# A change to a kernel

A Trainium2 kernel in raw Bass for eight cores. Each change is traced through the code before it is run; then its result is given, and at the end why.

## The inputs

From the reference program:

~~~python
D_MODEL = 1024
BATCH = 8
SEQ = 2048
DEPTH = 2
DEC_BATCH = 128
DEC_SEQ = 4
PAST_LEN = 16384
PAGE_SIZE = 128
HEAD_DIM = 64
W_A = 3 * D_MODEL // 8
W_B = 3 * D_MODEL // 8
W_C = D_MODEL // 4
A_HEADS = W_A // HEAD_DIM
B_HEADS = W_B // HEAD_DIM
C_HEADS = W_C // HEAD_DIM
MIX_WIDTH = W_A + W_B + W_C
A_KERNEL = 31
B_KERNEL = 3
CHUNK = 128
EPS = 1e-6
SPLIT_SIZES = (W_A, W_A, W_A, W_B, W_B, W_B, W_B, W_C, W_C, W_C)
IN_WIDTH = sum(SPLIT_SIZES)
kernel_name = "hybrid_conformer_shortconv_chunkmlp_step"
def setup_inputs(seed: int = 0) -> dict:
    key = jax.random.key(seed)
    ks = jax.random.split(key, 20)
    f32 = jnp.float32
    nrm = lambda k, s: jax.random.normal(k, s, f32)
    return {
        "x_prompt": nrm(ks[0], (BATCH, SEQ, D_MODEL)),
        "x_sample": nrm(ks[1], (DEC_BATCH, DEC_SEQ, D_MODEL)),
        "state_a_conv": 0.5 * nrm(ks[2], (DEPTH, DEC_BATCH, A_KERNEL - 1, W_A)),
        "state_b_conv": 0.5 * nrm(ks[3], (DEPTH, DEC_BATCH, B_KERNEL - 1, W_B)),
        "norm_g": 1.0 + 0.05 * nrm(ks[4], (DEPTH, D_MODEL)),
        "w_in": nrm(ks[5], (DEPTH, D_MODEL, IN_WIDTH)) * D_MODEL ** -0.5,
        "a_conv_w": nrm(ks[6], (DEPTH, A_KERNEL, W_A)) * A_KERNEL ** -0.5,
        "a_conv_b": 0.02 * nrm(ks[7], (DEPTH, W_A)),
        "a_ln_g": 1.0 + 0.05 * nrm(ks[8], (DEPTH, W_A)),
        "a_ln_b": 0.02 * nrm(ks[9], (DEPTH, W_A)),
        "b_conv_w": nrm(ks[10], (DEPTH, B_KERNEL, W_B)) * B_KERNEL ** -0.5,
        "c_ln_g": 1.0 + 0.05 * nrm(ks[11], (DEPTH, W_C)),
        "c_ln_b": 0.02 * nrm(ks[12], (DEPTH, W_C)),
        "c_ws": nrm(ks[13], (DEPTH, C_HEADS, CHUNK, CHUNK)) * CHUNK ** -0.5,
        "c_bs": 1.0 + 0.1 * nrm(ks[14], (DEPTH, C_HEADS, CHUNK)),
        "w_out": nrm(ks[15], (DEPTH, MIX_WIDTH, D_MODEL)) * MIX_WIDTH ** -0.5,
        "final_g": 1.0 + 0.05 * nrm(ks[16], (D_MODEL,)),
    }
~~~

## The kernel

This version passes the check below. Parts that the changes do not touch are left out, as marked.

~~~python
import numpy as np
from contextlib import ExitStack
import concourse.bass as bass
import concourse.mybir as mybir
from concourse.bass_utils import run_bass_kernel_spmd
F32 = mybir.dt.float32
BF16 = mybir.dt.bfloat16
AF = mybir.ActivationFunctionType
ALU = mybir.AluOpType
NCORES = 8
D = 1024
INW = 3456
NCT = INW // 128
WA = 384
WC = 256
DEPTH = 2
SEQ = 2048
NSEG = 16
DSEQ = 4
NS = NSEG * DSEQ
KA = 31
KB = 3
NB = 512
NBLK = SEQ // NB
NT = NB // 128
EPS = 1e-6
CT_AV, CT_AG, CT_AZ = 0, 3, 6
CT_BH, CT_BB, CT_BC, CT_BZ = 9, 12, 15, 18
CT_CU, CT_CV, CT_CZ = 21, 23, 25
GROUPS = [(CT_AV, 3), (CT_AG, 3), (CT_CV, 2), (CT_BH, 3), (CT_BC, 3), (CT_BB, 3), (CT_BZ, 3), (CT_CU, 2),
          (CT_CZ, 2), (CT_AZ, 3)]
STAGED = GROUPS[:5]
AW = NB + 32
SW = 36
SFLAT = NSEG * SW
A4W = SFLAT
SBLK = (2, 1)
PH = (False, True)
HX = (KA - 1) // 2
EW = AW // 2
class Op:
    __slots__ = ("eng", "fn", "deps", "multi", "dma", "idx", "sig", "prewait")
    def __init__(self, eng, fn, multi, dma, idx):
        self.eng, self.fn, self.multi, self.dma, self.idx = eng, fn, multi, dma, idx
        self.deps = set()
        self.sig = None
        self.prewait = None
class Sched:
    COMPUTE = ("pe", "act", "dve", "pool")
    MAXV = 4000
    NDMA = {"sp": 40, "pool": 24, "act": 8}
    def __init__(self):
        self.ops = []
        self.lastw = {}
        self.rd = {}
    def add(self, eng, fn, reads=(), writes=(), multi=False, dma=False):
        op = Op(eng, fn, multi, dma, len(self.ops))
        psr = [k for k in reads if isinstance(k, tuple) and k[0] == "psb"]
        if psr:
            reads = [k for k in reads if not (isinstance(k, tuple) and k[0] == "psb")]
            writes = list(writes) + psr
        for k in reads:
            w = self.lastw.get(k)
            if w is not None:
                op.deps.add(w)
        for k in writes:
            w = self.lastw.get(k)
            if w is not None:
                op.deps.add(w)
            op.deps.update(self.rd.get(k, ()))
        for k in reads:
            self.rd.setdefault(k, []).append(op.idx)
        for k in writes:
            self.lastw[k] = op.idx
            self.rd[k] = []
        op.deps.discard(op.idx)
        self.ops.append(op)
        return op
    def emit(self, nc, stack, block):
# ... lines 80 to 101 left out
        def getsem(name):
            if name not in sems:
                sems[name] = stack.enter_context(nc.semaphore(name))
            return sems[name]
# ... lines 106 to 166 left out
def build_program():
    nc = bass.Bass("TRN2", target_bir_lowering=False)
    S = Sched()
    def din(name, shape):
        return nc.dram_tensor(name, shape, F32, kind="ExternalInput").ap()
    def dout(name, shape):
        return nc.dram_tensor(name, shape, F32, kind="ExternalOutput").ap()
# ... lines 174 to 177 left out
    st_bt = din("st_bt", [DEPTH, 128, 3 * NSEG * 2])
    gn = din("gn", [DEPTH + 1, D])
    gc = din("gc", [128, 8])
    w_in = din("w_in", [DEPTH, NCT, 128, 1024])
# ... lines 182 to 195 left out
    sa_n = dout("sa_n", [DEPTH, 128, 3 * NS])
    sb_n = dout("sb_n", [DEPTH, 128, 3 * NSEG * 2])
    sv_s = dout("sv_s", [DEPTH, NS, WC])
    w1s = nc.dram_tensor("w1s", [NCT, 128, 1024], BF16).ap()
    xs = nc.dram_tensor("xs", [SEQ, D], F32).ap()
    hs = nc.dram_tensor("hs", [SEQ + NS, D], BF16).ap()
    ad4 = nc.dram_tensor("ad4", [2, 32, 12, AW], BF16).ap()
    ad4s = nc.dram_tensor("ad4s", [32, 12, SFLAT], BF16).ap()
    adx = nc.dram_tensor("adx", [2, 3, 2, 128, EW], BF16).ap()
    ads = nc.dram_tensor("ads", [3, 2, 128, SFLAT // 2], BF16).ap()
    cbd = nc.dram_tensor("cbd", [2, 3, 2, 128, NB // 2], F32).ap()
    csd = nc.dram_tensor("csd", [3, 2, 128, NS // 2], F32).ap()
    lns = nc.dram_tensor("lns", [2, 2, NT, 128], F32).ap()
    stack = ExitStack()
    with stack:
        def sb(name, shape, dt=F32):
            return stack.enter_context(nc.sbuf_tensor(name, shape, dt))
# ... lines 213 to 216 left out
        h_tm = sb("h_tm", [128, NH, D], BF16)
        h_fm = [sb("h_fm%d" % i, [128, 8, NB], BF16) for i in range(2)]
        h_fs = sb("h_fs", [128, 8, NS], BF16)
        mix = sb("mix", [128, 8, NB], BF16)
        mix_s = sb("mix_s", [128, 8, NS], BF16)
        A4 = sb("A4", [128, 12, A4W], BF16)
        A4f = A4[:].rearrange("p g t -> p (g t)")
        A4p = A4f[:, 0:12 * AW].rearrange("p (g t) -> p g t", t=AW)
        A8 = A4f[:, 0:24 * EW].rearrange("p (g t) -> p g t", t=EW)
        A8s = A4f.rearrange("p (g t) -> p g t", g=24)
        W4 = sb("W4", [128, 12, 8, 32], BF16)
        W8 = W4[:].rearrange("p b m c -> p (b m c)").rearrange("p (g s c) -> p g s c", g=24, s=4)
        a_ext = sb("a_ext", [128, 3, AW], BF16)
        aph = a_ext[:].rearrange("p c (f x) -> p c f x", f=2)
        a_s = sb("a_s", [128, 3 * SFLAT], BF16)
        asph = a_s[:].rearrange("p (f n) -> p f n", f=2)
        z_ext = sb("z_ext", [128, 3, NB + 2], BF16)
        z_s = sb("z_s", [128, 3 * NSEG * 6], BF16)
        t1 = sb("t1", [128, N1, NB])
        bb = sb("bb", [128, 3, NB])
        tC = sb("tC", [128, 2, NB])
        cb = sb("cb", [128, 3, NB])
        cbh = sb("cbh", [128, 3, NB], BF16)
        sq = sb("sq", [128, 3, NB], BF16)
        mvb = sb("mvb", [128, 2, NB])
        lnr = sb("lnr", [128, 2, 128])
        vn_bf = sb("vn_bf", [128, NT, WC], BF16)
        g_a = sb("g_a", [128, D])
        g_b = sb("g_b", [128, D])
        id_bf = sb("id_bf", [128, 128], BF16)
# ... lines 247 to 282 left out
        NBANK = 8
        pb = [stack.enter_context(nc.psum_tensor("pb%d" % i, [128, 512], F32)) for i in range(NBANK)]
        ring = {"bank": 0, "x": 0, "h": 0, "t": 0, "c": 0}
        span = {"bank": NBANK}
        SB = NBANK - 1
        def turn(name, n):
            v = ring[name]
            ring[name] = (v + 1) % n
            return v
        def bank():
            v = ring["bank"] % span["bank"]
            ring["bank"] = v + 1
            return v
        def pk(b):
            return ("psb", b)
        def act(out, in_, fn, reads, writes, **kw):
            S.add("act", lambda e: e.activation(out=out, in_=in_, func=fn, **kw), reads=reads, writes=writes)
        def tt(out, a, b, op, reads, writes, eng="dve"):
            S.add(eng, lambda e: e.tensor_tensor(out=out, in0=a, in1=b, op=op), reads=reads, writes=writes)
        def ts(out, a, s1, s2, op0, op1, reads, writes, eng="dve"):
            if op1 is None:
                S.add(eng, lambda e: e.tensor_scalar(out, a, s1, None, op0), reads=reads, writes=writes)
            else:
                S.add(eng, lambda e: e.tensor_scalar(out, a, s1, s2, op0, op1), reads=reads, writes=writes)
        def stt(out, a, s, b, op0, op1, reads, writes):
            S.add("dve", lambda e: e.scalar_tensor_tensor(out=out, in0=a, scalar=s, in1=b, op0=op0, op1=op1),
                  reads=reads, writes=writes)
        def dma(q, out, in_, reads, writes):
            S.add(q, lambda e: e.dma_start(out=out, in_=in_), reads=reads, writes=writes, dma=True)
        def mm(out, lhsT, rhs, start, stop, reads, writes, **kw):
            S.add("pe", lambda e: e.matmul(out, lhsT, rhs, start=start, stop=stop, **kw), reads=reads, writes=writes)
        def v4(ap):
            return ap.rearrange("p (g i) -> p g i", i=DSEQ)
        def load_win(l, c0, n):
            staged = l == 1 and (c0, n) in STAGED
            src = (w1s if staged else w_in[l])[c0:c0 + n].rearrange("c p e -> p c e")
            dma("pool", w_in_sb[:, c0:c0 + n].rearrange("p c k e -> p c (k e)"), src,
                [("w1s", c) for c in range(c0, c0 + n)] if staged else [], [("win", c) for c in range(c0, c0 + n)])
        def load_wout(l, hf, after=()):
            dma("pool", w_out_sb[:, :, hf * 512:(hf + 1) * 512], w_out[l][:, :, hf * 512:(hf + 1) * 512], list(after),
                [("wout", hf)])
        def prestage(i, after):
            c0, n = STAGED[i]
            dma("pool", w1s[c0:c0 + n].rearrange("c p e -> p c e"), w_in[1, c0:c0 + n].rearrange("c p e -> p c e"),
                after, [("w1s", c) for c in range(c0, c0 + n)])
        def x_load(src, rows, q, reads=()):
            i = turn("x", NX)
            dma(q, xr[0:rows, i, :], src, list(reads), [("xr", i)])
            return i
# ... lines 332 to 342 left out
        def h_scale(i, rows, c, g, gk):
            ht = turn("h", NH)
            stt(h_tm[0:rows, ht, :], xr[0:rows, i, :], rs[0:rows, c:c + 1], g[0:rows, :], ALU.mult, ALU.mult,
                [("xr", i), ("rs", c), gk], [("htm", ht)])
            return ht
        def h_first(i, rows):
            return h_scale(i, rows, rms(i, rows), g_a, "g_a")
        def h_turn(ht, rows=128):
            bk = bank()
            view = pb[bk][:].bitcast(BF16).rearrange("p (k t) -> p k t", t=128)
            for k in range(8):
                S.add("pe", lambda e, k=k: e.transpose(view[:, k, 0:rows], h_tm[0:rows, ht, k * 128:(k + 1) * 128],
                                                       id_bf[0:rows, 0:rows]),
                      reads=[("htm", ht), "id_bf"], writes=[pk(bk)])
            return bk, view
        def h_out(turned, par, j, split):
            bk, view = turned
            dst = h_fm[par][:, :, j * 128:(j + 1) * 128]
            if not split:
                act(dst, view, AF.Copy, [pk(bk)], [("hfm", par, j), ("hfm", par, j, 1)])
                return
            act(dst[:, 0:4], view[:, 0:4], AF.Copy, [pk(bk)], [("hfm", par, j)])
            S.add("dve", lambda e: e.tensor_copy(dst[:, 4:8], view[:, 4:8]), reads=[pk(bk)], writes=[("hfm", par, j, 1)])
        def h_load(b):
            S.add("sp", lambda e: e.dma_start_transpose(out=h_fm[b % 2][:, :, :], in_=hs[b * NB:(b + 1) * NB, :]),
                  reads=[("hs", b * NT + j) for j in range(NT)], writes=hkeys(b), dma=True)
        def h_load_s():
            S.add("sp", lambda e: e.dma_start_transpose(out=h_fs[:, :, :], in_=hs[SEQ:SEQ + NS, :]),
                  reads=[("hs", 16)], writes=["hfs"], dma=True)
        def hkeys(b):
            return [("hfm", b % 2, j) for j in range(NT)] + [("hfm", b % 2, j, 1) for j in range(NT)]
        def proj(ct, b):
            bk = bank()
            for k in range(8):
                mm(pb[bk][:, :], w_in_sb[:, ct, k, :], h_fm[b % 2][:, k, :], k == 0, k == 7,
                   [("win", ct)] + hkeys(b), [pk(bk)])
            return bk
        def proj_s(ct, bk, off):
            for k in range(8):
                mm(pb[bk][:, off:off + NS], w_in_sb[:, ct, k, :], h_fs[:, k, :], k == 0, k == 7,
                   [("win", ct), "hfs"], [pk(bk)])
        def fill_a4(b):
            d = ad4[b % 2]
            for q in range(4):
                dma("sp", d.rearrange("k (c q) t -> q k c t", q=4)[q], a_ext[32 * q:32 * q + 32, :, :],
                    [("aext", c) for c in range(3)], [("ad4", b % 2, q)])
            n = 12 * AW - 3
            for j in range(4):
                dma("sp", A4f[32 * j:32 * j + 32, 0:n], d.rearrange("k g t -> k (g t)")[:, j:j + n],
                    [("ad4", b % 2, q) for q in range(4)], [("a4", q, j) for q in range(4)])
        def fq(ap):
            return ap.rearrange("p (q f) -> p f q", f=2)
        def store_a8(c, b):
            dma("sp", adx[b % 2, c].rearrange("f p x -> p f x"), aph[:, c], [("aext", c)], [("adx", b % 2, c)])
        def load_a8(src, w, keys):
            n = 8 * w - 3
            for f in range(2):
                sv = src[:, f].rearrange("c (k g) x -> k c (g x)", g=8)
                for i in range(4):
                    dst = A4f[64 * f + 16 * i:64 * f + 16 * i + 16, 0:24 * w].rearrange("p (c n) -> p c n", c=3)
                    dma("sp", dst[:, :, 0:n], sv[:, :, i:i + n], keys(f), [("a8", f, i)])
        def fill_a8(b):
            load_a8(adx[b % 2], EW, lambda f: [("adx", b % 2, c) for c in range(3)])
        def fill_a8_s():
            for f in range(2):
                dma("sp", ads[:, f].rearrange("c p n -> p c n"), asph[:, f].rearrange("p (c n) -> p c n", c=3),
                    ["as"], [("ads", f)])
            load_a8(ads, SFLAT // 2, lambda f: [("ads", f)])
        def copy_a4(i):
            q, j = divmod(i, 4)
            av = A4p.rearrange("p (c q) t -> p c q t", q=4)
            n = NB + 28
            dst, src = av[32 * j:32 * j + 32, :, q, 0:n], a_ext[32 * q:32 * q + 32, :, j:j + n]
            keys = [("aext", c) for c in range(3)]
            if i % 3:
                act(dst, src, AF.Copy, keys, [("a4", q, j)])
            else:
                S.add("dve", lambda e: e.tensor_copy(dst, src), reads=keys, writes=[("a4", q, j)])
        def fill_a4_s():
            for q in range(4):
                dma("sp", ad4s.rearrange("k (c q) t -> q k c t", q=4)[q],
                    a_s[32 * q:32 * q + 32, :].rearrange("p (c t) -> p c t", c=3), ["as"], [("ad4s", q)])
            n = 12 * SFLAT - 3
            for j in range(4):
                dma("sp", A4f[32 * j:32 * j + 32, 0:n], ad4s.rearrange("k g t -> k (g t)")[:, j:j + n],
                    [("ad4s", q) for q in range(4)], [("a4", q, j) for q in range(4)])
        def glu(c, l, bv, bg):
            t = turn("t", N1)
            act(t1[:, t, :], pb[bg][:, :], AF.Tanh, [pk(bg)], [("t1", t)], scale=0.5)
            if PH[l]:
                stt(aph[:, c, :, HX:HX + NB // 2], fq(t1[:, t, :]), 1.0, fq(pb[bv][:, :]), ALU.add, ALU.mult,
                    [("t1", t), pk(bv)], [("aext", c)])
                return t
            stt(a_ext[:, c, KA - 1:KA - 1 + NB], t1[:, t, :], 1.0, pb[bv][:, :], ALU.add, ALU.mult,
                [("t1", t), pk(bv)], [("aext", c)])
            return t
        def avg(l, b, smp, hook):
            sbk = SB
            for c in range(3):
                bv = proj(CT_AV + c, b)
                if smp:
                    proj_s(CT_AV + c, sbk, c * NS)
                bg = proj(CT_AG + c, b)
                if smp:
                    proj_s(CT_AG + c, sbk, 192 + c * NS)
                t = glu(c, l, bv, bg)
                if PH[l]:
                    store_a8(c, b)
                if b == NBLK - 1:
                    stt(a32p[:, c, :], t1[:, t, NB - KA + 1:NB], 1.0, pb[bv][:, NB - KA + 1:NB], ALU.add, ALU.mult,
                        [("t1", t), pk(bv)], ["a32p"])
                hook(c)
            if PH[l]:
                fill_a8(b)
            else:
                fill_a4(b)
            if b == NBLK - 1:
                ts(a32p[:], a32p[:], 0.5, None, ALU.mult, None, ["a32p"], ["a32p"])
                dma("sp", sa_p[l], a32p[:].rearrange("p c k -> p (c k)"), ["a32p"], [("sa_p", l)])
            if smp:
                act(th_s[:], pb[sbk][:, 192:384], AF.Tanh, [pk(sbk)], ["th_s"], scale=0.5)
                if PH[l]:
                    for f in range(2):
                        stt(asph[:, f].rearrange("p (g x) -> p g x", x=SW // 2)[:, :, HX:HX + 2], v4(th_s[:])[:, :, f::2], 1.0,
                            v4(pb[sbk][:, 0:192])[:, :, f::2], ALU.add, ALU.mult, ["th_s", pk(sbk)], ["as"])
                else:
                    asg = a_s[:].rearrange("p (g r) -> p g r", r=SW)[:, :, KA - 1:KA - 1 + DSEQ]
                    stt(asg, v4(th_s[:]), 1.0, v4(pb[sbk][:, 0:192]), ALU.add, ALU.mult, ["th_s", pk(sbk)], ["as"])
                stt(cb_s[:], th_s[:], 1.0, pb[sbk][:, 0:192], ALU.add, ALU.mult, ["th_s", pk(sbk)], ["cb_s"])
                ts(cb_s[:], cb_s[:], 0.5, None, ALU.mult, None, ["cb_s"], ["cb_s"])
                dma("sp", sa_n[l], cb_s[:], ["cb_s"], [("sa_n", l)])
        def cv(l, b, smp):
            bks = [bank(), bank()]
            wv = [w_in_sb[:, CT_CV:CT_CV + 2, k, :] for k in range(8)]
            wk = [("win", CT_CV), ("win", CT_CV + 1)]
            for j in range(NT):
                bk, off = bks[j // 2], (j % 2) * WC
# ... lines 480 to 484 left out
                S.add("dve", lambda e, bk=bk, off=off, j=j: e.bn_stats(st6[:, j, :], pb[bk][:, off:off + WC]),
                      reads=[pk(bk)], writes=[("st6", j)])
                S.add("dve", lambda e, j=j: e.bn_aggr(mv[:, j, :], st6[:, j, :]), reads=[("st6", j)], writes=["mv"])
            ts(rsc[:], mv[:, :, 1], 1.0, EPS, ALU.mult, ALU.add, ["mv"], ["rsc"], eng="pool")
            tt(rsc[:], rsc[:], nhalf[:, 0:NT], ALU.pow, ["rsc", "nhalf"], ["rsc"], eng="pool")
            if smp:
                sbk = bank()
                for k in range(8):
                    mm(pb[sbk][0:NS, 0:WC].rearrange("p (a e) -> p a e", a=2), h_fs[:, k, :], wv[k], k == 0, k == 7,
                       wk + ["hfs"], [pk(sbk)])
                S.add("dve", lambda e: e.bn_stats(st6_s[:], pb[sbk][0:NS, 0:WC]), reads=[pk(sbk)], writes=["st6_s"])
                S.add("dve", lambda e: e.bn_aggr(mv_s[:], st6_s[:]), reads=["st6_s"], writes=["mv_s"])
                ts(rsc_s[:], mv_s[:, 1:2], 1.0, EPS, ALU.mult, ALU.add, ["mv_s"], ["rsc_s"], eng="pool")
# ... lines 498 to 511 left out
                tt(ncv_s[:], ncv_s[:], tC[0:64, 0, WC:2 * WC], ALU.add, ["ncv_s", ("tC", 0)], ["ncv_s"])
                dma("sp", sv_s[l], ncv_s[:], ["ncv_s"], [("sv_s", l)])
        def bhc(l, b, smp, norm, hook):
            sbk = SB
            for c in range(3):
                bh_ = proj(CT_BH + c, b)
                if smp:
                    proj_s(CT_BH + c, sbk, c * NS)
                bc_ = proj(CT_BC + c, b)
                if smp:
                    proj_s(CT_BC + c, sbk, 192 + c * NS)
                t = turn("t", N1)
                act(t1[:, t, :], pb[bh_][:, :], AF.Copy, [pk(bh_)], [("t1", t)])
                if c == 0:
                    norm()
                else:
                    zconv(l, c - 1)
                hook(c)
                tt(z_ext[:, c, 2:2 + NB], pb[bc_][:, :], t1[:, t, :], ALU.mult, [("t1", t), pk(bc_)], [("zext", c)])
                if b == NBLK - 1:
                    tt(z32p[:, c, :], pb[bc_][:, NB - 2:NB], t1[:, t, NB - 2:NB], ALU.mult, [("t1", t), pk(bc_)], ["z32p"])
            if b == NBLK - 1:
                dma("sp", sb_p[l], z32p[:].rearrange("p c k -> p (c k)"), ["z32p"], [("sb_p", l)])
            if smp:
                act(th_s[:], pb[sbk][:, 0:192], AF.Copy, [pk(sbk)], ["th_s"])
                zg = z_s[:].rearrange("p (g r) -> p g r", r=6)[:, :, 2:6]
                tt(zg, v4(pb[sbk][:, 192:384]), v4(th_s[:]), ALU.mult, ["th_s", pk(sbk)], ["zs"])
                tt(tC_s[:, 0:96].rearrange("p (g i) -> p g i", i=2), v4(pb[sbk][:, 192:384])[:, :, 2:4], v4(th_s[:])[:, :, 2:4],
                   ALU.mult, ["th_s", pk(sbk)], ["tC_s"])
                dma("sp", sb_n[l], tC_s[:, 0:96], ["tC_s"], [("sb_n", l)])
        def zconv(l, c):
            ts(bb[:, c, :], z_ext[:, c, 0:NB], colsA[:, l, c, 3:4], None, ALU.mult, None, [("zext", c), "colsA"],
               [("bb", c)])
            for k in (1, 2):
                stt(bb[:, c, :], z_ext[:, c, k:k + NB], colsA[:, l, c, 3 + k:4 + k], bb[:, c, :], ALU.mult, ALU.add,
                    [("zext", c), "colsA", ("bb", c)], [("bb", c)])
        def zconv_end(l, smp):
            S.add("dve", lambda e: e.tensor_copy(z_ext[:, :, 0:2], z_ext[:, :, NB:NB + 2]),
                  reads=[("zext", c) for c in range(3)], writes=[("zext", c) for c in range(3)])
            if smp:
                zv = z_s[:].rearrange("p (c g r) -> p c g r", c=3, r=6)
                bv = bb_s[:].rearrange("p (c g i) -> p c g i", c=3, i=DSEQ)
# ... lines 554 to 620 left out
        def shift_a(l):
            if PH[l]:
                av = a_ext[:].rearrange("p c (f x) -> p (c f) x", f=2)
                S.add("dve", lambda e: e.tensor_copy(av[:, :, 0:HX], av[:, :, NB // 2:NB // 2 + HX]),
                      reads=[("aext", c) for c in range(3)], writes=[("aext", c) for c in range(3)])
                return
            S.add("dve", lambda e: e.tensor_copy(a_ext[:, :, 0:KA - 1], a_ext[:, :, NB:NB + KA - 1]),
                  reads=[("aext", c) for c in range(3)], writes=[("aext", c) for c in range(3)])
        def bbz(l, b, c):
            b1, b2 = proj(CT_BB + c, b), proj(CT_BZ + c, b)
            return b1, b2
        def bbz_ew(c, b1, b2):
            t = turn("t", N1)
            act(t1[:, t, :], pb[b2][:, :], AF.Silu, [pk(b2)], [("t1", t)])
            tt(bb[:, c, :], pb[b1][:, :], bb[:, c, :], ALU.mult, [pk(b1), ("bb", c)], [("bb", c)])
            tt(mix[:, 3 + c, :], bb[:, c, :], t1[:, t, :], ALU.mult, [("bb", c), ("t1", t)], [("mix", 3 + c)])
        def bbz_s():
            sbk = SB
            for c in range(3):
                proj_s(CT_BB + c, sbk, c * NS)
                proj_s(CT_BZ + c, sbk, 192 + c * NS)
            act(th_s[:], pb[sbk][:, 192:384], AF.Silu, [pk(sbk)], ["th_s"])
            tt(bb_s[:], pb[sbk][:, 0:192], bb_s[:], ALU.mult, [pk(sbk), "bb_s"], ["bb_s"])
            tt(mix_s[:, 3:6, :].rearrange("p c t -> p (c t)"), bb_s[:], th_s[:], ALU.mult, ["bb_s", "th_s"], ["mixB_s"])
        def ln_rows(bk):
            for o, src, nm in ((0, cbh, "cbh"), (128, sq, "sq")):
                for c in range(3):
                    for j in range(NT):
                        mm(pb[bk][32 * j:32 * j + 32, o:o + 128], ones_bf[:, 0:32], src[:, c, j * 128:(j + 1) * 128],
                           c == 0, c == 2, ["ones_bf", (nm, c)], [pk(bk)], tile_position=(0, 32 * j))
# ... lines 651 to 658 left out
        def ln_mean(psm, psq, mean, var, bk, km, kv):
            act(mean, psm, AF.Copy, [pk(bk)], [km], scale=1.0 / WA)
            tt(var, mean, mean, ALU.mult, [km], [kv])
            stt(var, psq, 1.0 / WA, var, ALU.mult, ALU.subtract, [pk(bk), kv], [kv])
        def ln_rstd(var, kv):
            act(var, var, AF.Sqrt, [kv, "eps"], [kv], bias=eps_col[:, :], scale=1.0)
            S.add("dve", lambda e: e.reciprocal(var, var), reads=[kv], writes=[kv])
        def ln_spread(l, b):
            if PH[l]:
                dst = lns[b % 2].rearrange("a j t -> a (j t)").rearrange("a (f j t) -> f j a t", f=2, j=4)
                for f in range(2):
                    dma("sp", dst[f], lnr[16 * f:128:32, :, 0:64], ["lnm", "lnv"], [("lns", b % 2, f)])
            else:
                src = lnr[0:128:32]
                dma("sp", lns[b % 2].rearrange("a j t -> j a t"), src, ["lnm", "lnv"], [("lns", b % 2, f) for f in range(2)])
            dma("sp", mvb[:].rearrange("p a t -> p (a t)"), bass.AP(lns.tensor, (b % 2) * 2 * NB, [[0, 128], [1, 2 * NB]]),
                [("lns", b % 2, f) for f in range(2)], ["mvb"])
        def ln_apply(l, c):
            tt(cb[:, c, :], cb[:, c, :], mvb[:, 0, :], ALU.subtract, [("cb", c), "mvb"], [("cb", c)])
            tt(cb[:, c, :], cb[:, c, :], mvb[:, 1, :], ALU.mult, [("cb", c), "mvb"], [("cb", c)])
            act(cb[:, c, :], cb[:, c, :], AF.Silu, [("cb", c), "colsA"], [("cb", c)], bias=colsA[:, l, c, 2:3],
                scale=colsA[:, l, c, 1:2])
        def cuz(l, b, hc):
            b0 = bank()
            for j in range(NT):
                for hh in range(2):
                    h = 2 * hc + hh
                    mm(pb[b0][64 * hh:64 * hh + 64, j * 128:(j + 1) * 128], vn_bf[:, j, h * 64:(h + 1) * 64], wmT[:, h, :],
                       True, True, [("vn", j), "wmT"], [pk(b0)])
            b1, b2 = proj(CT_CU + hc, b), proj(CT_CZ + hc, b)
            tv = tC[:, hc, :].rearrange("p (j t) -> p j t", t=128)
            stt(tv, pb[b0][:, :].rearrange("p (j t) -> p j t", t=128), colsC[:, l, hc, 0:1],
                cbias[:, l, hc, :].unsqueeze(1).broadcast_to([128, NT, 128]), ALU.mult, ALU.add,
                [pk(b0), "colsC", ("cbias", l)], [("tC", hc)])
            tt(tC[:, hc, :], pb[b1][:, :], tC[:, hc, :], ALU.mult, [pk(b1), ("tC", hc)], [("tC", hc)])
            t = turn("t", N1)
            act(t1[:, t, :], pb[b2][:, :], AF.Silu, [pk(b2)], [("t1", t)])
            tt(mix[:, 6 + hc, :], tC[:, hc, :], t1[:, t, :], ALU.mult, [("tC", hc), ("t1", t)], [("mix", 6 + hc)])
        def cuz_s(l):
            sbk = SB
            for h in range(4):
                hc, hh = h // 2, h % 2
                mm(pb[sbk][64 * hh:64 * hh + 64, hc * NS:(hc + 1) * NS], vn_s[:, h * 64:(h + 1) * 64], wblk[:, h, :],
                   True, True, ["vn_s", "wblk"], [pk(sbk)])
            for hc in range(2):
                proj_s(CT_CU + hc, sbk, 128 + hc * NS)
                proj_s(CT_CZ + hc, sbk, 256 + hc * NS)
            for hc in range(2):
                stt(v4(tC_s[:, hc * NS:(hc + 1) * NS]), v4(pb[sbk][:, hc * NS:(hc + 1) * NS]), colsC[:, l, hc, 0:1],
                    cbias[:, l, hc, 0:DSEQ].unsqueeze(1).broadcast_to([128, NSEG, DSEQ]), ALU.mult, ALU.add,
                    [pk(sbk), "colsC", ("cbias", l)], ["tC_s"])
            tt(tC_s[:], pb[sbk][:, 128:256], tC_s[:], ALU.mult, [pk(sbk), "tC_s"], ["tC_s"])
            act(th_s[:, 0:128], pb[sbk][:, 256:384], AF.Silu, [pk(sbk)], ["th_s"])
            tt(mix_s[:, 6:8, :].rearrange("p c t -> p (c t)"), tC_s[:], th_s[:, 0:128], ALU.mult, ["tC_s", "th_s"],
               ["mixC_s"])
        def az(b, c):
            return proj(CT_AZ + c, b)
        def az_ew(l, c, bk):
# ... lines 717 to 723 left out
        def az_s():
            sbk = SB
            for c in range(3):
                proj_s(CT_AZ + c, sbk, c * NS)
            act(th_s[:], pb[sbk][:, 0:192], AF.Silu, [pk(sbk)], ["th_s"])
# ... lines 729 to 756 left out
        KORD = [3, 4, 5, 6, 7, 0, 1, 2]
        def o_mm(bk, hf, rows, lhs, keys, ks, start, stop):
            for k in ks:
                mm(pb[bk][0:rows, :], lhs(k), w_out_sb[:, k, hf * 512:(hf + 1) * 512], start and k == ks[0],
                   stop and k == ks[-1], keys(k) + [("wout", hf)], [pk(bk)])
        def o_add(bk, hf, rows, i):
            sl = slice(hf * 512, (hf + 1) * 512)
            tt(xr[0:rows, i, sl], pb[bk][0:rows, :], xr[0:rows, i, sl], ALU.add, [pk(bk), ("xr", i)], [("xr", i)])
        def o_tile(i, rows, lhs, keys):
            for hf in range(2):
                bk = bank()
                o_mm(bk, hf, rows, lhs, keys, KORD, True, True)
                o_add(bk, hf, rows, i)
# ... lines 770 to 783 left out
        def o_load(l, slot):
            if l == 0:
                return x_load(x_p[slot * 128:slot * 128 + 128, :], 128, "pool")
            return x_load(xs[slot * 128:slot * 128 + 128, :], 128, "pool", [("xs", slot)])
        def mix_p(j):
            return (lambda k: mix[:, k, j * 128:(j + 1) * 128]), (lambda k: [("mix", k)])
        def mix_smp():
            return (lambda k: mix_s[:, k, :]), (lambda k: ["mixB_s" if 3 <= k < 6 else ("mixC_s" if k >= 6 else "mixA_s")])
        def o_stage(l, b, ox, hooks, smp):
            done = None
            for j in range(NT):
                o_tile(ox[j], 128, *mix_p(j))
                fin = o_norm(l, b * NT + j, ox[j], 128)
                if j in hooks:
                    hooks[j]()
                if done:
                    done()
                done = fin
            if smp:
                o_tile(NX, NS, *mix_smp())
                done()
                done = o_norm(l, 16, NX, NS)
            done()
        def o_tail(l, b, ox):
            bks = [[bank(), bank()] for _ in range(2)]
            for ks, first, fin in ((KORD[0:5], True, False), (KORD[5:8], False, True)):
# ... lines 810 to 852 left out
        def build_w8(l, c, eng="dve"):
            S.add(eng, lambda e: e.tensor_tensor(
                out=W8[:, 8 * c:8 * c + 8].rearrange("p g s (k f) -> p (g s) k f", f=2),
                in0=id16[:].unsqueeze(1).unsqueeze(3).broadcast_to([128, 32, 16, 2]),
                in1=wcol[:, 64 * c:64 * c + 64].rearrange("p (n f) -> p n f", f=2).unsqueeze(2).broadcast_to([128, 32, 16, 2]),
                op=ALU.mult),
                reads=["wcol", "id16"], writes=[("w4", c)])
        def build_masks():
            tt(id16[:], id32[:, 0:16], id32[:, 16:32], ALU.add, ["id32"], ["id16"], eng="pool")
            tt(pm2[:, 0:8], id16[:, 0:8], id16[:, 8:16], ALU.add, ["id16"], ["pm2"], eng="pool")
            tt(pm2[:, 8:12], pm2[:, 0:4], pm2[:, 4:8], ALU.add, ["pm2"], ["pm2"], eng="pool")
            tt(pm2[:, 12:14], pm2[:, 8:10], pm2[:, 10:12], ALU.add, ["pm2"], ["pm2"], eng="pool")
            for dst, n, key in ((pm, 16, "pm"), (pms, 128, "pms")):
                ts(dst[:], pm2[:, 12:14].unsqueeze(2).broadcast_to([128, 2, n]), 2.0, None, ALU.mult, None, ["pm2"], [key],
                   eng="pool")
        def build_w(l, c, eng="dve"):
            if PH[l]:
                build_w8(l, c, eng)
            else:
                build_w4(l, c, eng)
        def load_wcol(l):
            if PH[l]:
                dma("sp", wcol[:], wc8[l], [], ["wcol"])
            else:
                dma("sp", wcol[:, 0:96], wc4[l], [], ["wcol"])
        def build_w4(l, c, eng="dve"):
            S.add(eng, lambda e: e.tensor_tensor(
                out=W4[:, 4 * c:4 * c + 4].rearrange("p b m c -> p (b m) c"),
                in0=id32[:].unsqueeze(1).broadcast_to([128, 32, 32]),
                in1=wcol[:, 32 * c:32 * c + 32].unsqueeze(2).broadcast_to([128, 32, 32]), op=ALU.mult),
                reads=["wcol", "id32"], writes=[("w4", c)])
        def load_mix(l):
            dma("sp", tC[:, 0, :], wst[l], [], [("tC", 0)])
            dma("sp", tC[0:64, 1, 0:256], wss[l], [], [("tC", 1)])
        def build_mix(l):
            tt(wmT[:], tC[:, 0, :].rearrange("p (h t) -> p h t", h=4), maskT[:].unsqueeze(1).broadcast_to([128, 4, 128]),
               ALU.mult, [("tC", 0), "maskT"], ["wmT"])
            tt(wblk[:], tC[0:64, 1, 0:256].rearrange("p (h t) -> p h t", h=4),
               maskT[0:64, 0:64].unsqueeze(1).broadcast_to([64, 4, 64]), ALU.mult, [("tC", 1), "maskT"], ["wblk"])
        def build_cbias(l):
            bk = bank()
            mm(pb[bk][:, :], ones_bf[:], wmT[:].rearrange("p h t -> p (h t)"), True, True, ["ones_bf", "wmT"], [pk(bk)])
            for h in range(4):
                hc, p0 = h // 2, 64 * (h % 2)
                stt(cbias[p0:p0 + 64, l, hc, :], pb[bk][p0:p0 + 64, h * 128:(h + 1) * 128], colsC[p0:p0 + 64, l, hc, 1:2],
                    cbias[p0:p0 + 64, l, hc, :], ALU.mult, ALU.add, [pk(bk), "colsC", ("cbias", l)], [("cbias", l)])
        def load_hist(l):
            cbk = [("cb", c) for c in range(3)]
            dma("sp", cb[:].rearrange("p c t -> p (c t)")[:, 0:3 * 480], st_at[l].rearrange("p c k -> p (c k)"), [], cbk)
            dma("sp", bb_s[:, 0:96], st_bt[l], [], ["bb_s"])
            dma("sp", tC[0:64, 0, :], bass.AP(cgb.tensor, l * 2 * WC, [[0, 64], [1, 2 * WC]]),
                [], [("tC", 0)])
            dma("sp", sa_o[l], st_a[l, :, DSEQ:KA - 1, :], [], [("sa_o", l)])
        def put_hist(l):
# ... lines 907 to 914 left out
            S.add("dve", lambda e: e.tensor_copy(z_s[:].rearrange("p (g r) -> p g r", r=6)[:, :, 0:2],
                                                 bb_s[:, 0:96].rearrange("p (g r) -> p g r", r=2)),
                  reads=["bb_s"], writes=["zs"])
        def g_row(dst, i, key):
            dma("sp", dst[:], bass.AP(gn.tensor, i * D, [[0, 128], [1, D]]), [], [key])
        for t_, v_, k_ in ((nhalf, -0.5, ["nhalf"]), (eps_col, EPS, ["eps"]), (id_bf, 0.0, ["id_bf"]),
# ... lines 921 to 935 left out
        def h_zero(j):
            ht = turn("h", NH)
            i, c = hx[j], cs[j]
            ts(h_tm[:, ht, :], xr[:, i, :], rs[:, c:c + 1], None, ALU.mult, None, [("xr", i), ("rs", c)], [("htm", ht)])
            bk, view = h_turn(ht)
            return bk, view
        def h_zero_out(j, turned):
            bk, view = turned
            tt(h_fm[0][:, :, j * 128:(j + 1) * 128], view, gcol[:].unsqueeze(2).broadcast_to([128, 8, 128]), ALU.mult,
               [pk(bk), "gcol"], [("hfm", 0, j), ("hfm", 0, j, 1)])
        def half(ct, bk, hf):
            for k in range(8):
                mm(pb[bk][:, hf * 256:(hf + 1) * 256], w_in_sb[:, ct, k, :], h_fm[0][:, k, hf * 256:(hf + 1) * 256],
                   k == 0, k == 7, [("win", ct), ("hfm", 0, 2 * hf), ("hfm", 0, 2 * hf + 1)], [pk(bk)])
        def first_avg():
            gb = {}
            def halves(c, hf):
                if hf == 0:
                    gb[c] = (bank(), bank())
                half(CT_AV + c, gb[c][0], hf)
                half(CT_AG + c, gb[c][1], hf)
# ... lines 957 to 966 left out
            glu(0, 0, *gb[0])
            if PH[0]:
                store_a8(0, 0)
            halves(1, 1)
            glu(1, 0, *gb[1])
            if PH[0]:
                store_a8(1, 0)
            halves(2, 0)
            halves(2, 1)
            glu(2, 0, *gb[2])
            if PH[0]:
                store_a8(2, 0)
                fill_a8(0)
        first_avg()
        load_win(0, CT_CV, 2)
        dma("sp", colsA[:].rearrange("p l c k -> p l (c k)"), cols.rearrange("l p k -> p l k"), [], ["colsA"])
        dma("sp", colsC[:].rearrange("p l c k -> p l (c k)"), colsc.rearrange("l p k -> p l k"), [], ["colsC"])
        load_wcol(0)
        dma("sp", cbias[:].rearrange("p l c k -> p l (c k)"), cbs_d.rearrange("l p k -> p l k"), [("hfm", 0, 3)],
            [("cbias", 0), ("cbias", 1)])
        load_mix(0)
        g_row(g_a, 0, "g_a")
        for a in range(4):
            S.add("pool", lambda e, a=a: e.affine_select(out=id32[:], in_=id32[:], pattern=[[-1, 32]],
                                                         compare_op=ALU.not_equal, fill=0.5, base=-32 * a,
                                                         channel_multiplier=1), reads=["id32"], writes=["id32"])
        build_masks()
        S.add("pool", lambda e: e.affine_select(out=maskT[:], in_=maskT[:], pattern=[[1, 128]], compare_op=ALU.is_ge,
                                                fill=0.0, base=0, channel_multiplier=-1), reads=["maskT"], writes=["maskT"])
        for c0, n in GROUPS[3:7]:
            load_win(0, c0, n)
        def x_tile(slot):
            return x_load(x_p[slot * 128:(slot + 1) * 128, :], 128, "pool")
        hx = [x_tile(NT + j) for j in range(NT)]
        for c0, n in GROUPS[7:]:
            load_win(0, c0, n)
        seq = [(l, b) for l in range(DEPTH) for b in range(NBLK)]
        pre = iter(range(len(STAGED)))
        a4i = iter(range(16))
        for idx, (l, b) in enumerate(seq):
            prev = seq[idx - 1] if idx else None
            nxt = seq[idx + 1] if idx + 1 < len(seq) else None
            smp = b == SBLK[l]
            pend = b == SBLK[l] + 1
            swap = l == 0 and b == NBLK - 1
            own_h = idx and nxt and nxt[0] == 0
            ox = []
            hts = []
            span["bank"] = NBANK - 1 if smp else NBANK
            def o_next():
                if prev:
                    ox.append(o_load(prev[0], prev[1] * NT + len(ox)))
            def chain(j, when):
                if when:
                    hts.append(h_first(hx[j], 128))
            def turn_out(j, when):
                if when:
                    h_out(h_turn(hts[j]), nxt[1] % 2, j, idx == 0)
            def avg_hook(c):
                chain(c, own_h)
                o_next()
                if c == 2:
                    turn_out(0, own_h)
# ... lines 1030 to 1055 left out
            def copies(n):
                if start and not PH[0]:
                    for _ in range(n):
                        copy_a4(next(a4i))
            copies(2)
            def bhc_hook(c):
                turn_out(c + 2, own_h and c < 2)
                copies(3)
# ... lines 1064 to 1069 left out
            if b == 0:
                build_cbias(l)
            def z_last():
                zconv(l, 2)
                zconv_end(l, smp)
            def conv_now():
                if PH[l]:
                    conv_ph(l, b)
                else:
                    conv(l)
                shift_a(l)
                if smp:
                    if PH[l]:
                        fill_a8_s()
                    else:
                        fill_a4_s()
                if b == NBLK - 1 and nxt:
                    S.add("dve", lambda e: e.memset(a_ext[:], 0.0), writes=[("aext", c) for c in range(3)])
            def rows():
                sbank = bank()
                n = 64 if PH[l] else 128
                if PH[l]:
                    ln_rows_ph(sbank)
                else:
                    ln_rows(sbank)
                ln_mean(pb[sbank][:, 0:n], pb[sbank][:, n:2 * n], lnr[:, 0, 0:n], lnr[:, 1, 0:n], sbank, "lnm", "lnv")
                ln_rstd(lnr[:, 1, 0:n], "lnv")
                ln_spread(l, b)
            if prev:
                o_stage(prev[0], prev[1], ox, {0: z_last, 1: conv_now, 2: rows}, pend)
            else:
                z_last()
            if b == NBLK - 1 and nxt:
                S.add("dve", lambda e: e.memset(z_ext[:, :, 0:2], 0.0), writes=[("zext", c) for c in range(3)])
            if prev and prev[0] != l:
                load_wout(1, 0)
                load_wout(1, 1)
            if l == 0 and idx and b + 2 < NBLK:
                hx = [x_tile((b + 2) * NT + j) for j in range(NT)]
            if l == 0 and b in (1, 2):
                for _ in range(3 if b == 1 else 2):
                    prestage(next(pre), ["mvb"])
            pbs = bbz(l, b, 0)
            bbz_ew(0, *pbs)
            copies(3)
            lead_s = l == 0 and b == SBLK[0] - 1
            if lead_s:
                hts.append(h_first(NX, NS))
            pbs = bbz(l, b, 1)
            bbz_ew(1, *pbs)
            copies(2)
            chain(0, start)
            if swap:
                build_w(1, 0, "pool")
            pbs = bbz(l, b, 2)
            bbz_ew(2, *pbs)
            chain(1, start)
            if lead_s:
                bk, view = h_turn(hts[-1], NS)
                act(h_fs[:], view[:, :, 0:NS], AF.Copy, [pk(bk)], ["hfs"])
            if not prev:
                conv_now()
            if smp:
                bbz_s()
            if swap:
                load_win(1, CT_BB, 3)
                load_win(1, CT_BZ, 3)
            cuz(l, b, 0)
            if not prev:
                rows()
            turn_out(0, start)
            chain(2, start)
            if swap:
                build_w(1, 1, "pool")
            if idx:
                ln_apply(l, 0)
            cuz(l, b, 1)
            turn_out(1, start)
            chain(3, start)
            if smp:
                cuz_s(l)
            if swap:
                load_win(1, CT_CU, 2)
                load_win(1, CT_CZ, 2)
                load_mix(1)
                build_w(1, 2, "pool")
            if idx:
                ln_apply(l, 1)
            zb = [az(b, 0), az(b, 1)]
            turn_out(2, start)
            zb.append(az(b, 2))
            if swap:
                load_win(1, CT_AZ, 3)
            turn_out(3, start)
            if start:
                hx = [x_tile(2 * NT + j) for j in range(NT)]
                load_wout(0, 0)
                load_wout(0, 1)
                g_row(g_b, 1, "g_b")
                ln_apply(l, 0)
                ln_apply(l, 1)
            ln_apply(l, 2)
            for c in range(3):
                az_ew(l, c, zb[c])
            if smp:
                az_s()
                if PH[l]:
                    conv_s_ph(l)
                else:
                    conv_s(l)
            if b == SBLK[l] - 1:
                load_hist(l)
            if l == 0 and b == NBLK - 1:
                g_row(g_a, 2, "g_a")
        ox = [o_load(1, (NBLK - 1) * NT + j) for j in range(NT)]
        o_tail(1, NBLK - 1, ox)
        with nc.Block() as block:
            S.emit(nc, stack, block)
    return nc
_CACHE = {}
def _get_program():
    if "nc" not in _CACHE:
        _CACHE["nc"] = build_program()
    return _CACHE["nc"]
def kernel(x_prompt, x_sample, state_a_conv, state_b_conv, norm_g, w_in, a_conv_w, a_conv_b, a_ln_g, a_ln_b,
# ... lines 1195 to 1198 left out
    def perm(a):
        a = f(a).copy()
        for l in range(DEPTH):
            if PH[l]:
                r = a[l].reshape(-1, 3, 16, 2, 4)
                a[l] = r.transpose(0, 1, 3, 4, 2).reshape(a[l].shape)
        return a
    def col3(a):
        return f(a).reshape(DEPTH, -1, 3, 128).transpose(0, 3, 2, 1)
# ... lines 1208 to 1212 left out
    az = slice(2 * WA, 3 * WA)
# ... lines 1214 to 1264 left out
    R = res.results
    def chan(a, n):
        return a.reshape(DEPTH, 128, 3, n).transpose(0, 3, 2, 1).reshape(DEPTH, n, WA)
# ... lines 1268 to 1279 left out
~~~

## The check

Each version is built for the chip and then run in the instruction-level simulator with its race detector on. The run must end, and the outputs must be finite and agree with the reference within bounds. A version can fail by a data race, a semaphore race, a deadlock, NaN or inf, wrong values, a read of memory that it has not written, or a refusal by the build. The simulator fills memory that was never written with NaN and refuses most reads of bytes that still belong to an earlier tile. The race detector takes semaphore waits and drains, with what follows from them, as order. Queue order serves between TensorE's matmuls and transposes, except in the row-tile case below; on another engine it does not order a compute instruction's write after an earlier compute instruction's read, whatever the distance. It also counts as data races, when nothing orders them, two engines on one PSUM bank and 32-partition quadrant, reads included; two matmuls from different row tiles of one tiling mode into one bank and quadrant; and two Pool instructions in which different Q7 cores both read or both write the same 16 partitions, the cores being counted from each operand's start partition. A wait on an engine's compute instruction covers its earlier compute instructions. Most reads of SBUF or PSUM bytes last written under another tensor's name are refused, padding included.

## Change 1, to the kernel above

~~~diff
--- before.py
+++ after.py
@@ -199,8 +199,6 @@
     w1s = nc.dram_tensor("w1s", [NCT, 128, 1024], BF16).ap()
     xs = nc.dram_tensor("xs", [SEQ, D], F32).ap()
     hs = nc.dram_tensor("hs", [SEQ + NS, D], BF16).ap()
-    ad4 = nc.dram_tensor("ad4", [2, 32, 12, AW], BF16).ap()
-    ad4s = nc.dram_tensor("ad4s", [32, 12, SFLAT], BF16).ap()
     adx = nc.dram_tensor("adx", [2, 3, 2, 128, EW], BF16).ap()
     ads = nc.dram_tensor("ads", [3, 2, 128, SFLAT // 2], BF16).ap()
     cbd = nc.dram_tensor("cbd", [2, 3, 2, 128, NB // 2], F32).ap()
@@ -381,15 +379,13 @@
             for k in range(8):
                 mm(pb[bk][:, off:off + NS], w_in_sb[:, ct, k, :], h_fs[:, k, :], k == 0, k == 7,
                    [("win", ct), "hfs"], [pk(bk)])
-        def fill_a4(b):
-            d = ad4[b % 2]
+        def fill_a4():
+            av = A4p.rearrange("p (c q) t -> p c q t", q=4)
+            n = NB + 28
             for q in range(4):
-                dma("sp", d.rearrange("k (c q) t -> q k c t", q=4)[q], a_ext[32 * q:32 * q + 32, :, :],
-                    [("aext", c) for c in range(3)], [("ad4", b % 2, q)])
-            n = 12 * AW - 3
-            for j in range(4):
-                dma("sp", A4f[32 * j:32 * j + 32, 0:n], d.rearrange("k g t -> k (g t)")[:, j:j + n],
-                    [("ad4", b % 2, q) for q in range(4)], [("a4", q, j) for q in range(4)])
+                for j in range(4):
+                    dma("sp", av[32 * j:32 * j + 32, :, q, 0:n], a_ext[32 * q:32 * q + 32, :, j:j + n],
+                        [("aext", c) for c in range(3)], [("a4", q, j)])
         def fq(ap):
             return ap.rearrange("p (q f) -> p f q", f=2)
         def store_a8(c, b):
@@ -419,13 +415,13 @@
             else:
                 S.add("dve", lambda e: e.tensor_copy(dst, src), reads=keys, writes=[("a4", q, j)])
         def fill_a4_s():
+            av = A4[:].rearrange("p (c q) t -> p c q t", q=4)
+            asv = a_s[:].rearrange("p (c t) -> p c t", c=3)
+            n = SFLAT - 3
             for q in range(4):
-                dma("sp", ad4s.rearrange("k (c q) t -> q k c t", q=4)[q],
-                    a_s[32 * q:32 * q + 32, :].rearrange("p (c t) -> p c t", c=3), ["as"], [("ad4s", q)])
-            n = 12 * SFLAT - 3
-            for j in range(4):
-                dma("sp", A4f[32 * j:32 * j + 32, 0:n], ad4s.rearrange("k g t -> k (g t)")[:, j:j + n],
-                    [("ad4s", q) for q in range(4)], [("a4", q, j) for q in range(4)])
+                for j in range(4):
+                    dma("sp", av[32 * j:32 * j + 32, :, q, 0:n], asv[32 * q:32 * q + 32, :, j:j + n],
+                        ["as"], [("a4", q, j)])
         def glu(c, l, bv, bg):
             t = turn("t", N1)
             act(t1[:, t, :], pb[bg][:, :], AF.Tanh, [pk(bg)], [("t1", t)], scale=0.5)
@@ -455,7 +451,7 @@
             if PH[l]:
                 fill_a8(b)
             else:
-                fill_a4(b)
+                fill_a4()
             if b == NBLK - 1:
                 ts(a32p[:], a32p[:], 0.5, None, ALU.mult, None, ["a32p"], ["a32p"])
                 dma("sp", sa_p[l], a32p[:].rearrange("p c k -> p (c k)"), ["a32p"], [("sa_p", l)])
@@ -488,7 +484,7 @@
             ts(rsc[:], mv[:, :, 1], 1.0, EPS, ALU.mult, ALU.add, ["mv"], ["rsc"], eng="pool")
             tt(rsc[:], rsc[:], nhalf[:, 0:NT], ALU.pow, ["rsc", "nhalf"], ["rsc"], eng="pool")
             if smp:
-                sbk = bank()
+                sbk = SB
                 for k in range(8):
                     mm(pb[sbk][0:NS, 0:WC].rearrange("p (a e) -> p a e", a=2), h_fs[:, k, :], wv[k], k == 0, k == 7,
                        wk + ["hfs"], [pk(sbk)])
@@ -515,11 +511,7 @@
             sbk = SB
             for c in range(3):
                 bh_ = proj(CT_BH + c, b)
-                if smp:
-                    proj_s(CT_BH + c, sbk, c * NS)
                 bc_ = proj(CT_BC + c, b)
-                if smp:
-                    proj_s(CT_BC + c, sbk, 192 + c * NS)
                 t = turn("t", N1)
                 act(t1[:, t, :], pb[bh_][:, :], AF.Copy, [pk(bh_)], [("t1", t)])
                 if c == 0:
@@ -533,6 +525,9 @@
             if b == NBLK - 1:
                 dma("sp", sb_p[l], z32p[:].rearrange("p c k -> p (c k)"), ["z32p"], [("sb_p", l)])
             if smp:
+                for c in range(3):
+                    proj_s(CT_BH + c, sbk, c * NS)
+                    proj_s(CT_BC + c, sbk, 192 + c * NS)
                 act(th_s[:], pb[sbk][:, 0:192], AF.Copy, [pk(sbk)], ["th_s"])
                 zg = z_s[:].rearrange("p (g r) -> p g r", r=6)[:, :, 2:6]
                 tt(zg, v4(pb[sbk][:, 192:384]), v4(th_s[:]), ALU.mult, ["th_s", pk(sbk)], ["zs"])
@@ -985,7 +980,6 @@
         dma("sp", cbias[:].rearrange("p l c k -> p l (c k)"), cbs_d.rearrange("l p k -> p l k"), [("hfm", 0, 3)],
             [("cbias", 0), ("cbias", 1)])
         load_mix(0)
-        g_row(g_a, 0, "g_a")
         for a in range(4):
             S.add("pool", lambda e, a=a: e.affine_select(out=id32[:], in_=id32[:], pattern=[[-1, 32]],
                                                          compare_op=ALU.not_equal, fill=0.5, base=-32 * a,
@@ -993,13 +987,14 @@
         build_masks()
         S.add("pool", lambda e: e.affine_select(out=maskT[:], in_=maskT[:], pattern=[[1, 128]], compare_op=ALU.is_ge,
                                                 fill=0.0, base=0, channel_multiplier=-1), reads=["maskT"], writes=["maskT"])
-        for c0, n in GROUPS[3:7]:
+        for c0, n in GROUPS[3:]:
             load_win(0, c0, n)
         def x_tile(slot):
             return x_load(x_p[slot * 128:(slot + 1) * 128, :], 128, "pool")
         hx = [x_tile(NT + j) for j in range(NT)]
-        for c0, n in GROUPS[7:]:
-            load_win(0, c0, n)
+        load_wout(0, 0)
+        load_wout(0, 1)
+        dma("sp", g_a[:], bass.AP(gn.tensor, 0, [[0, 128], [1, D]]), [("win", CT_BZ)], ["g_a"])
         seq = [(l, b) for l in range(DEPTH) for b in range(NBLK)]
         pre = iter(range(len(STAGED)))
         a4i = iter(range(16))
@@ -1096,7 +1091,7 @@
                 ln_rstd(lnr[:, 1, 0:n], "lnv")
                 ln_spread(l, b)
             if prev:
-                o_stage(prev[0], prev[1], ox, {0: z_last, 1: conv_now, 2: rows}, pend)
+                o_stage(prev[0], prev[1], ox, {0: z_last, 2: conv_now, 3: rows} if PH[l] else {0: z_last, 1: conv_now, 2: rows}, pend)
             else:
                 z_last()
             if b == NBLK - 1 and nxt:
@@ -1106,24 +1101,23 @@
                 load_wout(1, 1)
             if l == 0 and idx and b + 2 < NBLK:
                 hx = [x_tile((b + 2) * NT + j) for j in range(NT)]
-            if l == 0 and b in (1, 2):
-                for _ in range(3 if b == 1 else 2):
-                    prestage(next(pre), ["mvb"])
             pbs = bbz(l, b, 0)
             bbz_ew(0, *pbs)
             copies(3)
             lead_s = l == 0 and b == SBLK[0] - 1
             if lead_s:
                 hts.append(h_first(NX, NS))
+            if l == 0 and b in (1, 2):
+                for _ in range(3 if b == 1 else 2):
+                    prestage(next(pre), ["mvb"])
             pbs = bbz(l, b, 1)
             bbz_ew(1, *pbs)
             copies(2)
-            chain(0, start)
             if swap:
                 build_w(1, 0, "pool")
             pbs = bbz(l, b, 2)
             bbz_ew(2, *pbs)
-            chain(1, start)
+            chain(0, start)
             if lead_s:
                 bk, view = h_turn(hts[-1], NS)
                 act(h_fs[:], view[:, :, 0:NS], AF.Copy, [pk(bk)], ["hfs"])
@@ -1137,15 +1131,14 @@
             cuz(l, b, 0)
             if not prev:
                 rows()
-            turn_out(0, start)
-            chain(2, start)
+            chain(1, start)
             if swap:
                 build_w(1, 1, "pool")
             if idx:
                 ln_apply(l, 0)
             cuz(l, b, 1)
-            turn_out(1, start)
-            chain(3, start)
+            turn_out(0, start)
+            chain(2, start)
             if smp:
                 cuz_s(l)
             if swap:
@@ -1155,7 +1148,10 @@
                 build_w(1, 2, "pool")
             if idx:
                 ln_apply(l, 1)
-            zb = [az(b, 0), az(b, 1)]
+            zb = [az(b, 0)]
+            turn_out(1, start)
+            chain(3, start)
+            zb.append(az(b, 1))
             turn_out(2, start)
             zb.append(az(b, 2))
             if swap:
@@ -1163,8 +1159,6 @@
             turn_out(3, start)
             if start:
                 hx = [x_tile(2 * NT + j) for j in range(NT)]
-                load_wout(0, 0)
-                load_wout(0, 1)
                 g_row(g_b, 1, "g_b")
                 ln_apply(l, 0)
                 ln_apply(l, 1)
~~~

### Trace

Step 1. The diff, hunk by hunk.
- `ad4` and `ad4s` (DRAM) go.
- `fill_a4` becomes 16 SP copies `a_ext` -> `A4p`, one per (q, j), keys `("a4", q, j)`.
- `fill_a4_s` becomes 16 SP copies `a_s` -> `A4`, same keys.
- The `avg` call drops its argument.
- `cv` takes `sbk = SB` (bank 7) instead of `bank()`.
- `bhc` moves its six `proj_s` groups on bank 7 behind the c loop.
- `g_a` is loaded later and reads `("win", CT_BZ)`; `GROUPS[3:]` load together; `load_wout(0, ·)` moves up.
- The layer-1 hooks become 0, 2, 3.
- `prestage`, `chain`, `turn_out` and `az` move.

Step 2. Are the new `fill_a4` ranges in bounds? AW = 512 + 32 = 544 and n = 540. For j = 0 the source is columns 0..539, for j = 3 it is 3..542, below 544. The destination is columns 0..539 of each 544-wide group. Partitions: q = 0, j = 0 copies 0..31 to 0..31; q = 2, j = 1 copies 64..95 to 32..63; q = 3, j = 3 copies 96..127 to 96..127. Group index 4c + q matches the old `k (c q) t` order. Both sides are [32, 3, 540] with the partition in dim 0, the form the Trainium skill's DMA page asks for. An odd j gives a 2-byte-aligned bf16 start, legal by the SBUF page's element alignment rule. Source columns 542 and 543 were already read whole by the old code, and `copy_a4` reads up to 542, so no new byte is read.

Step 3. Are destination columns 540..543 missed by a reader? They used to be filled, except for the last three of group 11. With 31 taps in groups of four, eight shifts of 4 reach 28 + 512 = 540 columns, that is 0..539. `copy_a4` fills the same `n = NB + 28` for block 0 under the same view. The body of `conv` is left out; block 0 runs through it with exactly these columns written.

Step 4. Does `fill_a4_s` cover its reader? n = 576 - 3 = 573; source j = 3 spans 3..575. Fifteen segments of 36 give 540, plus shift 28, plus four positions: the last index is 571. The old flat copy ended group 11 at 573 as well. `conv_s` is left out; the printed layout needs no more.

Step 5. Ordering of those copies. Old DMA j wrote all four q keys; a new one writes only its own (q, j), which is what `copy_a4` does. In `add`, a write takes `op.deps.update(self.rd.get(k, ()))`, so a copy waits for the matmuls that read the same key. Every copy reads all three `("aext", c)`, so the `shift_a` write waits for all 16. The sample copies come after `conv(l)` in `conv_now` and replace the same keys. Completion is awaited per dependency; queue order is not used. The keys that `conv_s` reads are on left-out lines.

Step 6. Layer 1 overlays the same bytes under `("a8", f, i)` keys. What orders `fill_a8` at idx 4 behind `conv` of idx 3? `fill_a8` reads `adx`, which reads `aext`, written by `glu`, which waits for projections issued on PE after that conv. A wait on an engine's compute instruction covers its earlier compute instructions, and conv in turn waited for the fills. This chain does not pass through `ad4`. `load_a8` itself writes the bytes that layer 1 uses: 8w - 3 of 8w per c. With w = 272 the gap is columns 269..271 of a group, while 256 + 12 = 268 columns are needed.

Step 7. Bank 7 in `cv`. With smp, span is 7, so `bank()` gives 0..6 and never 7. `avg` puts six groups at columns 0..383 and reads them through `th_s`, `as` and `cb_s`, all before it returns. Then `cv` writes `pb[7][0:64, 0:256]` with start at k = 0; `pk(7)` orders it after those reads, since `psb` reads are turned into writes. Each group finishes before the next one opens in the bank, so cleared `has_written` bits harm no open sum, as the PSUM page describes. M = 64 touches quadrants 0 and 1 only, and later groups restart.

Step 8. Is the `cv` sample data overwritten before use? `bn_stats` reads it at once. The later normalising read is in left-out lines; `bhc` calls `norm()` at c = 0. Before, `proj_s` for c = 0 preceded `norm()`, which on bank 7 would have destroyed the values. Now the `proj_s` loop stands after all three trips, so `norm()` is recorded first and the bank key makes PE wait. Between `cv` and `norm()`, the printed code uses only `bank()`. Whether `late_s` reads the bank after `bhc` cannot be seen.

Step 9. Do the moved `bhc` groups still feed their readers? BH goes to 0, 64, 128 and BC to 192, 256, 320; the `th_s` copy and the `zg` multiply follow them. The `win` and `hfs` keys are unchanged. One fewer `bank()` call shifts the ring: `bks` takes two, `bh_` and `bc_` two more before `norm()`, and a `turn_out` between them at most one, so at most five of seven, and nothing held is overtaken.

Step 10. The start chain at idx 0. Recorded order: chain 0, chain 1, turn 0, chain 2, turn 1, chain 3, turn 2, turn 3. The old order was the same sequence, so `h_tm` slots turn as before. Held `zb` banks: az 0, turn 1, az 1, turn 2, az 2, turn 3 make six of eight, and `az_ew` comes before another `bank()`. `hx` is reassigned only after chain 3.

Step 11. `g_a` and the Pool loads. `g_a` waits for the load of win 18, recorded earlier on Pool. It is written before `chain(0, start)` reads it. Every dependency points to an earlier op and every queue follows recording order, so there is no cycle, even with more SP slots turning through `NDMA`; `emit` is left out. `load_wout(0, ·)` has no earlier reader among the printed lines, and its first printed use is `o_tile` at idx 1.

Step 12. Hooks 2 and 3 in layer 1. `z_last` still runs at 0, conv before rows, and one `o_tile` still separates them. `ln_spread` precedes `ln_apply`. `prestage` still follows the rows that write `mvb`, and precedes the layer-1 `load_win`.

Step 13. Weighing. No fault follows from the printed lines. The riskiest new access is `cv` on bank 7, closed by moving the `proj_s` loop behind `norm()` together with the `pk` key; next are the narrower `A4` fills, closed by `n = NB + 28` in `copy_a4`. What remains are unseen reads in `cv_norm`, `late_s` and `conv_s`. The forecast is that the version passes.

Verdict before the run: it passes the check (chance of passing: 84 in 100).

### Result

The version failed with a data race.

~~~text
RaceCondition: Single-core race (core 0)
WRITE(A4) without proper synchronization with prior op READ(A4) which is PE instruction #1343, but this WRITE is only synchronized with PE instructions through #1342. The current op is SDMA packets on HWDGE queue of SP (qSPDynamicHW) engines 0,1,2,3,4,5,6,7,8,9,10,11,12,13,14,15 (#66 on engine 0).
Prior Instruction I-3741 :  PE Matmult out=[dt.float32@pb4_set+16384:[[512, 32], [1, 512]]] in=[dt.bfloat16@A4_set+4924:[[6912, 128], [1, 512]], dt.bfloat16@W4_set+2528:[[3072, 128], [1, 32]]] start_tensor_calc=False stop_tensor_calc=True tile_size=(128, 32) tile_position=(0, 32)  update:S[c_pe_0]++1
Current Instruction I-133 :  SP DMACopy wait:S[c_pe_0]>=139 out=[dt.bfloat16@A4_set:[[6912, 32], [2304, 3], [1, 573]]] in=[dt.bfloat16@a_s_set:[[1728, 32], [576, 3], [1, 573]]] queue=qSPDynamicHW mode=Copy oob_is_err=True cce_op=AluOpType.bypass single_packet=False ant_dge_precooked=False  update:S[d_sp_26]+=16
~~~

## Trying a fix

The SP copy writes partitions 0..31 of `A4` from `a_s`, 573 columns in three groups 2304 apart: `fill_a4_s` at q = 0, j = 0. Its wait, `S[c_pe_0]>=139`, covers PE through #1342, but matmul #1343 reads columns 4924..5435. In the prompt layout that is 9 * 544 + 28, group 9, so c = 2, q = 1. The sample layout is 576 wide, so group 8 is written at 4608..5180, across that read. The change's `[("a4", q, j)]` names only q = 0, whereas the old copy named all four. A repair must wait for every q's readers on these partitions, so each sample copy names all four q keys. `fill_a4` has the reverse change of width at b = 3, but its `aext` data comes from `glu` behind projections recorded after `conv_s`, which orders it.

~~~diff
--- before.py
+++ after.py
@@ -422,5 +422,5 @@
                 for j in range(4):
                     dma("sp", av[32 * j:32 * j + 32, :, q, 0:n], asv[32 * q:32 * q + 32, :, j:j + n],
-                        ["as"], [("a4", q, j)])
+                        ["as"], [("a4", g, j) for g in range(4)])
         def glu(c, l, bv, bg):
             t = turn("t", N1)
~~~

Each sample copy now depends on the last reads under all four q keys of its j, so matmul #1343 is covered. The four q copies of one j also wait for one another, and any later reader waits for the last of them. All dependencies point backward, so no cycle arises, and no space is added. The remaining risk is a second fault in left-out readers, chiefly the sample data of `cv` on bank 7. Chance of passing: 83 in 100.

The patched version passed the check.

The run confirms that the reported race is gone and that no second fault showed in the simulator; the patched version was not run on a chip. It cures the fault, with more order than needed: the four copies of one j write disjoint groups yet now run one after another. The try also asked too much in "must wait for every q's readers": the bytes of a q = 0 copy overlap only block groups of q = 0 and q = 1. The keys that `conv` and `conv_s` read are on left-out lines, so that the four keys reach matmul #1343 is borne out by the run and not by the printed code. The direct copies stay. `fill_a4` keeps narrow keys across the change of width and rests on the `aext` chain.

## Why change 1 failed

The rule is in the code: `Sched.add` orders accesses by key alone, so two accesses that conflict on any byte must share a key, unless another chain of dependencies orders them. Change 1 gives a sample copy one (q, j) key, although in the 576-wide layout it writes bytes that `conv` reads under another q in the 544-wide one. `a_s` was filled before `conv`, so its data does not hold the copy back either. Before the change, the four q keys on each DMA into `A4` did.

On a chip nothing orders the DMA behind that matmul either, and the Trainium skill's overview calls unsynchronised access a real hazard. How often the DMA's start latency would hide it was not measured.

The trace in hindsight. Step 5 drew a false conclusion from a line that is true of the keys: "The sample copies come after `conv(l)` in `conv_now` and replace the same keys." It assumed that equal keys mean equal bytes. Its support, that one (q, j) per copy "is what `copy_a4` does", holds only inside the 544 layout that `copy_a4` and `fill_a4` share.

Steps 2 to 4 used both pitches, 544 for the block and 576 for the samples, but never laid one over the other. The printed lines sufficed to see the overlap, though not the order of the reads in `conv`: `A4p` is built with `t=AW`, while the new `fill_a4_s` uses `A4[:]`. Sample group 4 (q = 0) covers 2304..2876, and block group 5 (q = 1) begins at 2720, so a q = 0 write meets q = 1 data. The old key list over all four q, which step 5 itself noted, was the protection being removed.

Step 13 therefore ranked the wrong access first and called the A4 fills closed by `n = NB + 28`, a bound on width that says nothing about order. The bank arguments of steps 7 to 10 met no objection in the run of the patched version.

To carry over. When a change narrows a dependency key from a whole buffer to a part of it, compute the byte range behind that key in every layout that uses the buffer, and check that accesses which overlap across layouts still share a key or are ordered by another chain.
